# A change to a kernel

A Trainium2 kernel in Tile. Each change is traced through the code before it is run; then its result is given, and at the end why.

## The inputs

From the reference program:

~~~python
D_MODEL = 1024
BATCH = 1
SEQ = 256
DEPTH = 1
CHUNK = 64
EPS = 1e-6
GLA_HEADS = 4
GLA_DK = 128
GLA_DV = 128
GLA_LOWRANK = 16
GLA_TAU = 16.0
GLA_QK = GLA_HEADS * GLA_DK
GLA_V = GLA_HEADS * GLA_DV
SGU_GROUPS = 4
SGU_GROUP_DIM = 128
SGU_BLOCK = 128
SGU_W = SGU_GROUPS * SGU_GROUP_DIM
PEER_HEADS = 8
PEER_DKEY = 256
PEER_NKEYS = 128
PEER_TOPK = 16
PEER_EXPERTS = PEER_NKEYS * PEER_NKEYS
PEER_TOKEN_BLOCK = 128
IN_COLS = (GLA_QK, GLA_QK, GLA_V, GLA_V, GLA_LOWRANK, SGU_W, SGU_W, D_MODEL, D_MODEL)
IN_WIDTH = sum(IN_COLS)
GRID_W = 64
CTX_LEN = 256
RET_HEADS = 4
RET_DK = 256
RET_DV = 512
RET_CHUNK = 128
FOURIER_GROUPS = 4
FOURIER_DG = 256
D_FF = 2816
ROPE_BASE = 10000.0
N_MOD = 9
RET_QK = RET_HEADS * RET_DK
RET_V = RET_HEADS * RET_DV
FOURIER_W = FOURIER_GROUPS * FOURIER_DG
IN_COLS_2 = 2 * RET_QK + 2 * RET_V + FOURIER_W + 2 * D_MODEL
_drawn_inputs = setup_inputs
def setup_inputs(seed=0):
    out = dict(first_inputs(seed))
    for name, value in second_inputs(seed + 1).items():
        if name != "x":
            out[name + "_2"] = value
    return out
def setup_inputs(seed=0):
    import zlib
    import numpy as np
    out = dict(_drawn_inputs(seed))
    spreads = {}
    factors = {'gla_norm_g': 3.865,
     'sgu_ln_g': 6.014,
     'sgu_ln_b': 6.093,
     'sgu_b': 3.85,
     'final_g': 2.771,
     'c_ctx_2': 3.789,
     'b_ada_2': 3.154,
     'norm_ffn1_2': 8.0,
     'norm_mix_2': 8.0,
     'ret_gn_w_2': 25.823,
     'norm_ffn2_2': 31.095,
     'norm_final_2': 8.103}
    for name, (base, spread) in spreads.items():
        noise = np.random.default_rng([zlib.crc32(name.encode()), seed]).standard_normal(out[name].shape)
        drawn = base * np.exp(spread * noise) if base else spread * noise
        out[name] = __import__('jax').numpy.asarray(drawn.astype(out[name].dtype))
    for name, factor in factors.items():
        out[name] = (out[name] * factor).astype(out[name].dtype)
    return out
~~~

## The kernel

This version passes the check below. Parts that the changes do not touch are left out, as marked.

~~~python
from contextlib import ExitStack
import numpy as np
import concourse.bacc as _bacc
import concourse.bass as bass
import concourse.tile as _tile
from concourse import mybir
from concourse._compat import with_exitstack
from concourse.bass_utils import run_bass_kernel_spmd as _run
F32 = mybir.dt.float32
F32R = mybir.dt.float32r
F16 = mybir.dt.float16
U16 = mybir.dt.uint16
# ... lines 13 to 16 left out
P = 128
T = 256
D = 1024
KD = D // P
EPS = 1e-6
NEG = -3.0e38
NFF = 22
# ... lines 24 to 41 left out
        self.nc, self.raw, self.split = nc, raw, split
        self.ahead_raw, self.ahead_split = ahead_raw, ahead_split
        self.row, self.ahead_row, self.row_end = None, 0, 0
        self.late, self.soon = [], []
    def later(self, fn, n=0):
        self.late.append([n, fn])
# ... lines 48 to 50 left out
        fs, self.soon = self.soon, []
# ... lines 52 to 63 left out
    def run(self, items, begin=None):
# ... lines 65 to 89 left out
        for kind, ap, fn in items:
# ... lines 91 to 119 left out
def merge(main, fill, first=0, every=1.0):
    out, k, acc = [], 0, 0.0
    n = 0
    for it in main:
# ... lines 124 to 135 left out
def over(a, at, last, b):
    at = {n: list(x) for n, x in at.items()}
    total, done = sum(c for c, _ in b), 0.0
# ... lines 139 to 142 left out
    for i, it in enumerate(a):
# ... lines 144 to 148 left out
    for i, it in enumerate(a):
# ... lines 150 to 156 left out
def body(ctx, tc, I, out):
    nc = tc.nc
    act, dve, pe, pool = nc.scalar, nc.vector, nc.tensor, nc.gpsimd
    const = ctx.enter_context(tc.tile_pool(name="const", bufs=1))
# ... lines 161 to 166 left out
    em = Emit(nc, rawp, splp, RAW, 3)
    def bankA():
        return psA.tile([P, 512], F32, name="acc", tag="acc")
    def bankB():
        return psB.tile([P, 512], F32, name="wk", tag="wk")
# ... lines 172 to 176 left out
    def table(func):
        act.activation(out=dummy, in_=one, func=func)
    vec = const.tile([P, NVEC], F32, name="vec")
    modx = const.tile([P, 72], F32, name="modx")
# ... lines 181 to 194 left out
    NSCR = {"pa": 6, "pb": 3, "pd": 4}
    def scr(wk, shape=(P, 512)):
        return wk.tile(list(shape), F32, name="scr", tag="scr", bufs=NSCR[wk.name])
    def ones_sum(qs, bank=bankB):
        ps = bank()
# ... lines 200 to 212 left out
    def parts(x, gain, y, wk, ready=None, pairs=range(4)):
# ... lines 214 to 225 left out
        def squares():
            for p in pairs:
                qs.append(scr(wk))
                act.activation(out=qs[-1], in_=x[:, 2 * p:2 * p + 2, :].rearrange("p a t -> p (a t)"), func=AF.Square)
        return his, lows, squares, qs
    def parts_of(x, gain, y, wk, ready, then=None):
        his, lows, squares, qs = parts(x, gain, y, wk, ready)
        his()
        lows()
        em.later(lambda: (table(AF.Sqrt), squares()))
        if then is not None:
            em.later(then)
        return qs
    def mm3s(ps, sp, xh, xl, width):
        for k in ORDER:
            sl = slice(k * P, k * P + P)
            for (hi, lo), o in zip(sp, ps):
                pe.matmul(o, hi[:, sl], xh[:, k, :width], start=k == ORDER[0], stop=False)
                pe.matmul(o, lo[:, sl], xh[:, k, :width], start=False, stop=False)
        for k in ORDER:
            sl = slice(k * P, k * P + P)
            for (hi, lo), o in zip(sp, ps):
                pe.matmul(o, hi[:, sl], xl[:, k, :width], start=False, stop=k == ORDER[-1])
    def late_norm(x, r, gain, n, of, when, shift=None, lag=1):
        def f(d):
            hi, lo = n()
            t = of(d)
            dve.scalar_tensor_tensor(out=t, in0=x[:, d, :], scalar=gain[:, d:d + 1], in1=r, op0=ALU.mult, op1=ALU.mult)
            if shift is None:
                em.later(lambda: act.copy(hi[:, d, :], t))
                em.later(lambda: dve.tensor_tensor(out=lo[:, d, :], in0=t, in1=hi[:, d, :], op=ALU.subtract), lag)
                return
            sh = shift[:, d:d + 1]
            em.later(lambda: act.activation(out=hi[:, d, :], in_=t, func=AF.Identity, bias=sh))
            em.later(lambda: dve.scalar_tensor_tensor(out=lo[:, d, :], in0=t, scalar=sh, in1=hi[:, d, :],
                                                      op0=ALU.add, op1=ALU.subtract), lag)
        for d in range(KD):
            if when is None:
                f(d)
            else:
                em.later(lambda d=d: f(d), when[d])
    def shift_parts(c0, y):
        sh = modx[:, c0:c0 + 8].unsqueeze(2).to_broadcast([P, KD, 2])
        act.copy(y[0][:, :, T:T + 2], sh)
        dve.tensor_tensor(out=y[1][:, :, T:T + 2], in0=sh, in1=y[0][:, :, T:T + 2], op=ALU.subtract)
    def root(ps, scale=1.0 / D, bias=None):
        r = npool.tile([P, T], F32, name="rr", tag="rr", bufs=1)
        act.activation(out=r, in_=ps[:, :T], func=AF.Sqrt, bias=(eps if bias is None else bias)[:, 0:1], scale=scale)
        return r
    def unit_y(ap, y, evac, bank, width=T + 2):
        def fn(hi, lo):
            ps = bank()
            chunks(ps[:, :width], hi, lo, y(), width, ORDER)
            em.later(lambda: evac(ps))
        return ("w", ap, fn)
    def shifted(ps, wk):
        c = wk.tile([P, 1], F32, name="dc", tag="dc", bufs=4)
        dve.tensor_copy(c, ps[:, T:T + 1])
        return c
    def npair(pl, tag, width=T):
        full = T + 2 if pl is npool else T
        hi = pl.tile([P, KD, full], F32R, name=tag + "hi", tag=tag + "hi")
        lo = pl.tile([P, KD, full], F32R, name=tag + "lo", tag=tag + "lo")
        return hi[:, :, :width], lo[:, :, :width]
    def apair():
        return [npool.tile([P, T], F32R, name=n, tag=n, bufs=2) for n in ("ah", "al")]
    def split(src, hi, lo):
        act.copy(hi, src)
        dve.tensor_tensor(out=lo, in0=src, in1=hi, op=ALU.subtract)
# ... lines 295 to 297 left out
    def chunks(o, hi, lo, x, width, order=range(KD)):
        xh, xl = x
        for k in order:
            sl = slice(k * P, k * P + P)
            mm3(o, hi[:, sl], lo[:, sl], xh[:, k, :width], xl[:, k, :width], k == order[0], k == order[-1])
    def fm(ap, x, evac, bank=bankB):
        def fn(hi, lo):
            ps = bank()
            chunks(ps[:, :T], hi, lo, x(), T)
            em.later(lambda: evac(ps))
        return ("w", ap, fn)
    def tm(aps, xs, evac, bank):
        box = {}
        items = []
        for u in range(4):
            def fn(hi, lo, u=u):
                if u == 0:
                    box["ps"] = [[bank() for _ in range(2)] for _ in xs]
                for kk in range(2):
                    k = 2 * u + kk
                    sl = slice(kk * 512, kk * 512 + 512)
                    for i, x in enumerate(xs):
                        xh, xl = x()
                        for t in range(2):
                            ts = slice(t * P, t * P + P)
                            o = box["ps"][i][t]
                            pe.matmul(o, xh[:, k, ts], hi[:, sl], start=k == 0, stop=False)
                            pe.matmul(o, xh[:, k, ts], lo[:, sl], start=False, stop=False)
                            pe.matmul(o, xl[:, k, ts], hi[:, sl], start=False, stop=k == KD - 1)
                if u == 3:
                    for i in range(len(xs)):
                        for t in range(2):
                            em.later(lambda i=i, t=t: evac(i, t, box["ps"][i][t]))
            items.append(("w", aps[u], fn))
        return items
    class Acc:
        def __init__(self, bank=bankA):
            self.b, self.bank = None, bank
        def step(self, hi, lo, xh, xl, first, last):
            if first:
                self.b = [self.bank() for _ in range(4)]
            for d in range(KD):
                sl = slice(d * P, d * P + P)
                o = self.b[d // 2][:, (d % 2) * T:(d % 2) * T + T]
                mm3(o, hi[:, sl], lo[:, sl], xh, xl, first and d % 2 == 0, last and d % 2 == 1)
        def o(self, d):
            return self.b[d // 2][:, (d % 2) * T:(d % 2) * T + T]
    def gate_y(pa_, pb_, wk):
        ca, cb = shifted(pa_, wk), shifted(pb_, wk)
        s = wk.tile([P, T], F32, name="xs", tag="xs", bufs=2)
        u = E_["p"].tile([P, T], F32, name="nn", tag="nn", bufs=3)
        dve.tensor_tensor(out=s, in0=pa_[:, :T], in1=E_["r"], op=ALU.mult)
        dve.tensor_tensor(out=u, in0=pb_[:, :T], in1=E_["r"], op=ALU.mult)
        def silu():
            act.activation(out=s, in_=s, func=AF.Silu, bias=ca)
# ... lines 353 to 418 stand in the diff
        def gate_c(j):
            ps = hold.pop(("c", j))
# ... lines 421 to 487 stand in the diff
    A = ExitStack()
    pa = A.enter_context(tc.tile_pool(name="pa", bufs=1))
    hst = A.enter_context(tc.tile_pool(name="hst0", bufs=1))
    x0 = hst.tile([P, KD, T], F32, name="x0")
    nc.sync.dma_start(out=x0[:, 0:4, :], in_=I["x"][:, 0:4, :])
    act.dma_start(out=vec, in_=I["vec"])
    ones = const.tile([P, P], F32, name="ones")
    dve.memset(ones, 1.0)
    warm = bankB()
# ... lines 497 to 499 left out
    def load_cs(queue, *ns):
        for n in ns or range(2):
            queue.dma_start(out=K["cs"][n], in_=I["cc"][n].partition_broadcast(P))
    def silu_cs():
        for n in range(2):
            act.activation(out=K["cs"][n], in_=K["cs"][n], func=AF.Silu)
# ... lines 506 to 531 left out
    pool.dma_start(out=wgu, in_=I["wgu"])
# ... lines 533 to 535 left out
    def load_rest():
        for nm in rows:
            nc.sync.dma_start(out=rows[nm], in_=I[nm].partition_broadcast(P))
        nc.sync.dma_start(out=wsT, in_=I["wsT"])
        for n in range(2):
            nc.sync.dma_start(out=kT[n], in_=I[("k1", "k2")[n]])
    n1 = npair(npool, "n")
    def begin(fetch):
        his, lows, squares, S["q"] = parts(x0, V("norm1_g"), Y1(), pa)
        em.ahead_raw, em.ahead_split = 1, 0
        fetch()
        nc.sync.dma_start(out=x0[:, 4:8, :], in_=I["x"][:, 4:8, :])
        em.ahead_raw = RAW
# ... lines 549 to 554 left out
        em.ahead_split = 3
        em.later(lambda: (squares(), qsum(S["q"])))
        em.later(norm1, 2)
    def norm1():
        S["r"] = root(ones_sum(S["q"][:1], bankA))
        dve.reciprocal(out=S["r"], in_=S["r"])
        late_norm(x0, S["r"], V("norm1_g"), lambda: n1, lambda d: scr(pa)[:, :T], [0, 0, 1, 1, 2, 2, 3, 3])
# ... lines 562 to 564 left out
    pool.dma_start(out=dr, in_=I["decay"].partition_broadcast(P))
    lg = const.tile([P, 8], F32, name="lg")
    def mask_w():
# ... lines 568 to 584 left out
    def ev_tm(dst):
        def f(i, t, ps):
            act.copy(dst[:, t, :], ps)
# ... lines 588 to 595 left out
    def ev_r(j):
        def f(ps):
            dve.tensor_tensor(out=silr[:, j, :], in0=ps[:, :T], in1=S["r"], op=ALU.mult)
            em.later(lambda: act.activation(out=silr[:, j, :], in_=silr[:, j, :], func=AF.Silu))
# ... lines 600 to 610 left out
    def gla_z():
        b = [bankB() for _ in range(2)]
# ... lines 613 to 633 left out
    def gla_k(t):
        def f():
            ps = bankB()
            pe.matmul(ps, maskL, la[:, t, :], start=True, stop=True)
            def g():
                e = scr(pa)
                act.activation(out=e, in_=ps, func=AF.Exp)
                dve.tensor_tensor(out=ktm[:, t, :], in0=e, in1=ktm[:, t, :], op=ALU.mult)
            em.later(g)
        return ("e", None, f)
    def gla_dec():
        ps = bankB()
# ... lines 646 to 650 left out
    def gla_kv(c):
# ... lines 652 to 669 left out
    def gla_o(p):
        def f():
            ps = bankB()
            for hh in range(2):
                h = 2 * p + hh
                for c in range(4):
                    pe.matmul(ps[:, hh * T + c * 64:hh * T + c * 64 + 64], S["st", c][:, h, :],
                              qT[:, h, c * 64:c * 64 + 64], start=True, stop=True)
            o = pa.tile([P, 2, T], F32, name="go", tag="go", bufs=2)
            sq = scr(pa)
            def g():
                act.copy(o.rearrange("p a t -> p (a t)"), ps)
                act.activation(out=sq, in_=ps, func=AF.Square)
            em.later(g)
            S["go", p] = (o, sq)
        return ("e", None, f)
    def gla_n():
        ps = bankB()
# ... lines 688 to 699 left out
    def gla_r(p):
        def f():
            dg = scr(pa, (P, 4, P))
            for n in range(4):
                dve.tensor_scalar(out=dg[:, n, :], in0=ident, scalar1=S["gr"][:, 4 * p + n:4 * p + n + 1], scalar2=None,
                                  op0=ALU.mult)
            def g():
                S["gb", p] = bankA()
                pe.matmul(S["gb", p], ones, dg.rearrange("p n t -> p (n t)"), start=True, stop=True)
            em.later(g, 1)
        return ("e", None, f)
    def gla_y(p):
        def f():
            o, r = S["go", p][0], S["gb", p]
            dve.tensor_tensor(out=o.rearrange("p a t -> p (a t)"), in0=o.rearrange("p a t -> p (a t)"), in1=r,
                              op=ALU.mult)
            for hh in range(2):
                h = 2 * p + hh
                dve.scalar_tensor_tensor(out=o[:, hh, :], in0=o[:, hh, :], scalar=V("gla_norm_g")[:, h:h + 1],
                                         in1=silr[:, h, :], op0=ALU.mult, op1=ALU.mult)
            split(o, ya[0][:, 2 * p:2 * p + 2, :], ya[1][:, 2 * p:2 * p + 2, :])
        return ("e", None, f)
    vn = pa.tile([P, 2, 512], F32, name="vn")
    def sgu_st():
# ... lines 724 to 734 left out
    def sgu_ln(t):
        def f():
            mv, sd = S["mv", t], S["sd", t]
            dve.reciprocal(out=sd[:, 1:2], in_=sd[:, 0:1])
            n = scr(pa)
            dve.scalar_tensor_tensor(out=mv[:, 1:2], in0=mv[:, 0:1], scalar=-1.0, in1=sd[:, 1:2],
                                     op0=ALU.mult, op1=ALU.mult)
            act.activation(out=n, in_=gsv[:, t, :], func=AF.Identity, scale=sd[:, 1:2], bias=mv[:, 1:2])
            dve.tensor_tensor(out=n, in0=n, in1=rows["sgu_ln_g"], op=ALU.mult)
            dve.tensor_tensor(out=vn[:, t, :], in0=n, in1=rows["sgu_ln_b"], op=ALU.add)
        return ("e", None, f)
    def sgu_mix(p):
        def f():
            ps = bankB()
            for gg in range(2):
                g = 2 * p + gg
                for b in range(2):
                    c0 = gg * T + b * P
                    pe.matmul(ps[:, c0:c0 + P], vn[:, b, g * P:g * P + P], wsT[:, g, :], start=True, stop=True)
            def h():
                m = scr(pa, (P, 2, 2, P))
                bs = rows["sgu_b"].rearrange("p (g i) -> p g i", g=4)[:, 2 * p:2 * p + 2, :]
                dve.tensor_tensor(out=m, in0=ps.rearrange("p (g b i) -> p g b i", g=2, b=2),
                                  in1=bs.unsqueeze(2).to_broadcast([P, 2, 2, P]), op=ALU.add)
                y = m.rearrange("p g b i -> p g (b i)")
                dve.tensor_tensor(out=y, in0=y, in1=gsu[:, 2 * p:2 * p + 2, :], op=ALU.mult)
                em.later(lambda: split(y, yb[0][:, 2 * p:2 * p + 2, :], yb[1][:, 2 * p:2 * p + 2, :]))
            em.later(h)
        return ("e", None, f)
    def ev_gelu_tm(i, t, ps):
        act.activation(out=gsv[:, t, :], in_=ps, func=AF.Gelu_apprx_tanh)
    w1 = I["w1"]
    evsu = ev_act(gsu, AF.Gelu_apprx_tanh)
    evga, evgb = ev_act(sga, AF.Tanh, 0.5), ev_act(sgb, AF.Tanh, 0.5)
    def first_unit(hi, lo):
        ps, (yh, yl) = bankA(), Y1()
        for ks in (ORDER[:4], ORDER[4:]):
            for k in ks:
                for x in (yh, yl):
                    pe.matmul(ps[:, :T], hi[:, k * P:k * P + P], x[:, k, :], start=x is yh and k == ORDER[0], stop=False)
# ... lines 775 to 778 left out
    units += [unit_y(w1[9 + j], Y1, lambda ps, j=j: em.later(lambda: ev_q(j)(ps), 2 - j) if j < 3 else ev_q(j)(ps),
                     bankA if j < 3 else bankB, T) for j in range(1, 4)]
    units += [unit_y(w1[4], Y1, ev_alr, bankB, T)]
    units += [unit_y(w1[21 + j], Y1, ev_r(j), bankB, T) for j in range(4)]
    units += tm(w1[0:4], [X1], ev_tm(ktm), bankA) + tm(w1[5:9], [X1], ev_tm(vtm), bankA)
    units += tm(w1[13:17], [X1], ev_gelu_tm, bankA) + [fm(w1[17 + j], X1, evsu(j)) for j in range(4)]
    units += [fm(w1[25 + j], X1, evga(j)) for j in range(8)] + [fm(w1[33 + j], X1, evgb(j)) for j in range(8)]
    mh = pa.tile([P, KD, T], F32R, name="mh")
    ml = pa.tile([P, KD, T], F32R, name="ml")
    def branch(u, y, is_b):
        def fn(hi, lo):
            ps = bankB()
# ... lines 791 to 797 left out
            def g():
# ... lines 799 to 801 left out
                else:
# ... lines 803 to 806 left out
                    em.later(lambda: split_half(t, mh[:, j2, :], ml[:, j2, :]))
            em.later(g)
        return fn
    wb = [("w", I["wb"][u], branch(u, yb, True)) for u in range(4)]
    units += wb + [("w", I["wa"][u], branch(u, ya, False)) for u in range(4)]
    accw = Acc()
    hres = x0
    def wout(k):
        def fn(hi, lo):
            accw.step(hi, lo, mh[:, k, :], ml[:, k, :], k == 0, k == KD - 1)
            if k == KD - 1:
                wdone()
        return fn
# ... lines 820 to 824 left out
    def norm2():
        S["r"] = root(ones_sum(S["q"][:1]))
        table(AF.Gelu_apprx_tanh)
        dve.reciprocal(out=S["r"], in_=S["r"])
        hT["n2"] = npair(npool, "n")
        late_norm(hres, S["r"], V("norm2_g"), X2, lambda d: hres[:, d, :], [0, 0, 0, 0, 0, 1, 1, 1])
    units += [("w", I["wo"][k], wout(k)) for k in range(KD)]
# ... lines 832 to 841 stand in the diff
                dve.tensor_tensor_reduce(out=K["junk"] if w else raw, in0=raw, in1=K["cs"][w], scale=1.0,
                                         scalar=V("b_ada_2")[:, j:j + 1], op0=ALU.mult, op1=ALU.add,
                                         accum_out=dst[:, j:j + 1])
            if j < 40:
                dot(modc, 1)
                em.later(lambda: dot(modx, 0), 1)
            else:
                dot(modx, 0)
        return ("r", I["ada"][j], fn)
    adas = [ada(j) for j in range(72)]
    items = []
    for n, u in enumerate(units):
        items += at.get(n, []) + [u]
        if n in ADA_A:
            items.append(adas[ADA_A.index(n)])
    B = {}
# ... lines 858 to 879 left out
    def ctx_norm(name, c0, x, qs, n):
        st = {}
        def a():
# ... lines 883 to 886 left out
            for j, q in enumerate(st["q"]):
                act.activation(out=q, in_=x()[:, 2 * j:2 * j + 2, :].rearrange("p a t -> p (a t)"), func=AF.Square)
        def b(func):
            st["r"] = root(ones_sum(st["q"][:1]))
            table(func)
            dve.reciprocal(out=st["r"], in_=st["r"])
        def c(when):
            late_norm(x(), st["r"], st["g"], n, lambda d: x()[:, d, :], when, modc[:, c0:c0 + 8], 0)
        return a, lambda: qsum(st["q"]), b, c
    def ev_qc(j):
        def f(ps):
            q = B["p"].tile([P, T], F32, name="qc", tag="qc", bufs=3)
            act.copy(q, ps[:, :T])
            B["qc", j] = q
        return f
    def score(j):
        def f():
            q = B.pop(("qc", j))
            ps = bankA()
            for t in range(2):
                pe.matmul(ps[:, t * P:t * P + P], q[:, t * P:t * P + P], kT[j % 2], start=True, stop=True)
            def g():
                for t in range(2):
                    act.copy(B["s", j % 2, t][:, j // 2, :], ps[:, t * P:t * P + P])
            em.soon.append(g)
        return ("e", None, f)
    def top16(which, width):
        rep = [B["p"].tile([P, width], F32, name=f"rep{width}", tag=f"rep{width}", bufs=2) for _ in which]
# ... lines 915 to 1076 left out
    def q_bank(n):
        if n == len(S["qb"]):
            S["qb"].append(bankA() if n < 4 else bankB())
        return S["qb"][n]
    def first_units(sp):
        ps = [q_bank(n) for n in range(2)]
        mm3s([p[:, :T] for p in ps], sp, *Y1(), T)
        em.later(norm2, 1)
    def early_q(j):
        n, a = [(n, js.index(j)) for n, js in enumerate(QB) if j in js][0]
        return unit_y(I["wq"][j], Y1, lambda ps: None, lambda: q_bank(n)[:, a * T:a * T + T], T)
    NQ = 2 * len(QB)
    items += [("w", list(I["wq"][0:2]), first_units)] + [early_q(j) for j in range(2, NQ - 1)]
# ... lines 1090 to 1092 left out
    for j in range(NQ, 16):
# ... lines 1094 to 1096 left out
        if j > NQ and j % 2 == 0:
            items.append(topk(0, (j - NQ) // 2 - 1))
        items.append(fm(I["wq"][j], X2, ev_qc(j)))
# ... lines 1100 to 1111 left out
    for g in range(T // NG):
        for n, it in enumerate(gbuild(0, g)):
            gb.setdefault(GB0 + g * GB1 // 31 + 2 * n, []).append(it)
    for b in range(2):
        gb[GB0 + GB1 + 3 + b] = [E(lambda b=b: ready(b, B["G", 0][:, b, :]))]
# ... lines 1117 to 1134 left out
    def load_ctx(n):
        pool.dma_start(out=part(40 + 4 * n, 4), in_=I["ctx"][:, 4 * n:4 * n + 4, :])
    def load_rows():
        em.rows(lambda n: flat(part(28 + 4 * (n % 3), 4)), 2, ADA_C)
    accp = Acc()
    def ready(b, a):
        ah, al = apair()
        split(a, ah, al)
        C["a", b] = (ah, al)
    def ready1(b):
# ... lines 1145 to 1148 left out
        elif n + 8 < 32:
# ... lines 1150 to 1153 left out
    def expert_v(b):
        def fn(hi, lo):
            ah, al = C.pop(("a", b))
            accp.step(hi, lo, ah, al, b == 0, b == P - 1)
            if b == P - 1:
                done_c()
            elif b < 62:
                em.soon.append(lambda: ready(b + 2, B["G", 0][:, b + 2, :]))
            elif b < P - 2:
                em.soon.append(lambda: ready1(b + 2))
        return fn
    E_ = {}
    Ex = ExitStack()
    def open_pd():
        Gx.close()
        Sx.close()
        pd = Ex.enter_context(tc.tile_pool(name="pd", bufs=1))
        E_["p"] = pd
        E_["x"] = pd.tile([P, KD, T], F32, name="x")
        h1 = pd.tile([P, KD, T], F32, name="h1")
        E_["h1"] = h1
        pool.dma_start(out=h1, in_=hD)
# ... lines 1176 to 1190 left out
    def done_c():
        pd, x, h1, fg = E_["p"], E_["x"], E_["h1"], V("final_g")
        def add(d):
            dve.tensor_tensor(out=h1[:, d, :], in0=accp.o(d), in1=h1[:, d, :], op=ALU.add)
        E_["q"] = parts_of(h1, E_["g"], E_["y"], pd, add)
    def rest_c():
        pd, x, h1, qs, fg = E_["p"], E_["x"], E_["h1"], E_["q"], V("final_g")
        ps = bankA()
        for k in range(KD):
            pe.matmul(ps[:, :T], E_["w"][:, k, :], qs[k // 2][:, (k % 2) * T:(k % 2) * T + T], start=k == 0,
                      stop=k == KD - 1)
# ... lines 1202 to 1208 stand in the diff
        def sum_x():
            s1 = ones_sum(qs[:1])
            E_["r1"] = scr(pd)[:, :T]
            act.activation(out=E_["r1"], in_=s1[:, :T], func=AF.Sqrt, bias=eps[:, 0:1], scale=1.0 / D)
            table(AF.Silu)
        def x_c(d):
            dve.scalar_tensor_tensor(out=x[:, d, :], in0=h1[:, d, :], scalar=fg[:, d:d + 1], in1=E_["r1"],
# ... lines 1216 to 1220 left out
        for n, f in enumerate(steps):
            em.later(f, 2 * n + 8)
    def ev(b):
        return ("w", I["pv"][b], expert_v(b))
    first = []
# ... lines 1226 to 1232 stand in the diff
             50: lambda: load_early(5), 52: lambda: load_ctx(0), 54: lambda: load_ctx(1), 55: silu_cs,
             56: lambda: load_early(6), 58: lambda: load_early(7), 60: load_rows}
    for b in range(64):
        if b == 44:
            first.append(E(open_rows))
        first += [ev(b)]
        first += places.get(b, [])
        if b in loads:
            first.append(E(loads[b]))
# ... lines 1242 to 1247 left out
    steps = [[a] for a in adas[n:ADA_C]] + [[("e", None, f)] for f in (
        lambda: (nc_pair(), table(AF.Sqrt), nca()), ncq, lambda: em.later(lambda: ncb(AF.Silu)),
        lambda: em.later(lambda: ncc([0, 1, 2, 3, 4, 5, 6, 7])))]
    items += [("e", None, open_c)] + first + [("e", None, Cgx.close)]
    for i, u in enumerate(second):
        items.append(u)
        if i > 1 and i % 3 == 0 and steps:
            items += steps.pop(0)
    assert not steps
    items += [("e", None, em.flush), ("e", None, open_pd), ev(P - 2), ev(P - 1)]
    def gain_of(pl, name, c0):
        g = pl.tile([P, KD], F32, name="gain", tag="gain", bufs=3)
        dve.scalar_tensor_tensor(out=g, in0=modx[:, c0:c0 + 8], scalar=1.0, in1=V(name), op0=ALU.add, op1=ALU.mult)
        return g
    def half_gate(c0, factor):
        hg = E_["p"].tile([P, KD], F32, name="hg", tag="hg", bufs=2)
        dve.tensor_scalar(out=hg, in0=modx[:, c0:c0 + 8], scalar1=factor, scalar2=None, op0=ALU.mult)
        return hg
    def add_to_x(acc, hg):
        x = E_["x"]
        def add(d):
            dve.scalar_tensor_tensor(out=x[:, d, :], in0=acc.o(d), scalar=hg[:, d:d + 1], in1=x[:, d, :],
                                     op0=ALU.mult, op1=ALU.add)
        return add
    def x_prep(name, c0, g0, factor, y):
        E_["hg"] = half_gate(g0, factor)
        E_["g"] = gain_of(E_["p"], name, c0 + 8)
        E_["y"] = y()
# ... lines 1276 to 1287 stand in the diff
    Mx, Kx, Ax = ExitStack(), ExitStack(), ExitStack()
    def open_d():
        M["p"] = Mx.enter_context(tc.tile_pool(name="pm", bufs=1))
        M["ctx"] = M["p"].tile([P, KD, T], F32, name="ctx", tag="cx", bufs=1)
# ... lines 1292 to 1305 stand in the diff
            E_["r"] = root(ones_sum(E_["q"][:1], bankA))
            table(func)
            dve.reciprocal(out=E_["r"], in_=E_["r"])
        em.later(f, 3)
    def f1_done(acc):
        x = E_["x"]
        add = add_to_x(acc, E_["hg"])
        for d in ORDER:
            add(d)
        def squares():
            table(AF.Sqrt)
            E_["q"] = [scr(E_["p"]) for _ in range(4)]
            for j, q in enumerate(E_["q"]):
                act.activation(out=q, in_=flat(x[:, 2 * j:2 * j + 2, :]), func=AF.Square)
            x_sums(AF.Exp)
        def norm():
# ... lines 1322 to 1334 stand in the diff
        return M["nc"]
    def ctx_done():
        hg = E_["p"].tile([P, KD], F32, name="hgc")
        dve.tensor_scalar(out=hg, in0=modc[:, 16:24], scalar1=0.5, scalar2=None, op0=ALU.mult)
        for d in ORDER:
            dve.scalar_tensor_tensor(out=M["ctx"][:, d, :], in0=accc.o(d), scalar=hg[:, d:d + 1],
                                     in1=M["ctx"][:, d, :], op0=ALU.mult, op1=ALU.add)
        M["nc"] = [y[:, :, :T] for y in ypair()]
        a, q, b, c = ctx_norm("norm_mix_2", 24, lambda: M["ctx"], lambda: [scr(E_["p"]) for _ in range(4)], XC)
        em.later(lambda: (table(AF.Sqrt), a()))
        em.later(q, 1)
        em.later(lambda: (b(AF.Exp), c(range(KD))), 3)
    def open_k():
        E_["fx"].close()
        ps = Mx.enter_context(tc.tile_pool(name="psg", bufs=1))
# ... lines 1350 to 1360 left out
        pool.dma_start(out=M["rope"], in_=I["tab"][:, 0:2 * T].rearrange("p (a t) -> p a t", a=2))
        E_["fx"] = ExitStack()
        E_["fp"] = E_["fx"].enter_context(tc.tile_pool(name="pe", bufs=1))
# ... lines 1364 to 1382 left out
    def dist_x():
        pf = E_["fp"]
# ... lines 1385 to 1392 left out
    def dist_c():
        w = E_["fp"].tile([P, 2, 384], F32, name="dw", tag="dw", bufs=1)
# ... lines 1395 to 1408 left out
    def decay_c(h):
        if h % 2 == 0:
            M["de"] = E_["fp"].tile([P, 2, 384], F32, name="de", tag="dk" if h else "dx", bufs=1)
# ... lines 1412 to 1414 left out
    def qk(h, which):
        def rot(ps):
            M["ps"] = ps
        def rot2(ps1):
# ... lines 1419 to 1421 left out
            t = [scr(pd, (P, 2, T)) for _ in range(2)]
# ... lines 1423 to 1428 left out
            em.later(lambda: split(u, *dst))
        def both(n, f):
            def fn(hi, lo):
                ps = bankB()
                chunks(ps[:, T:], hi, lo, XC(), T)
                chunks(ps[:, :T], hi, lo, XN(), T)
                em.later(lambda: (f(ps), split(ps[:, T:], *[m[:, n, :] for m in M["kc"]])))
            return ("w", I["wqk"][8 + 2 * h + n], fn)
        if which:
            return [both(0, rot), both(1, rot2)]
        return [fm(I["wqk"][2 * h], XN, rot), fm(I["wqk"][2 * h + 1], XN, rot2)]
    def ev_v(i, t, ps):
        hi, lo = M["vc" if i else "vx"]
# ... lines 1442 to 1448 left out
    def gunit(h, j):
        def ev(ps):
            act.activation(out=E_["h1"][:, 4 * (h % 2) + j, :], in_=ps[:, :T], func=AF.Silu)
            if j == 3:
                table(AF.Sqrt)
        return fm(I["wg"][4 * h + j], XN, ev)
# ... lines 1455 to 1475 left out
    def att_o(h):
        def f():
# ... lines 1478 to 1481 left out
            for p in range(2):
# ... lines 1483 to 1493 left out
                for cc in range(2):
                    c = 2 * p + cc
                    dve.scalar_tensor_tensor(out=n[:, cc, :], in0=ps[:, cc * T:cc * T + T],
                                             scalar=V("ret_gn_w_2")[:, 4 * h + c:4 * h + c + 1],
                                             in1=E_["h1"][:, 4 * (h % 2) + c, :], op0=ALU.mult, op1=ALU.mult)
                ns.append(n)
                if s is None:
# ... lines 1501 to 1506 left out
    def att_n(h):
        def f():
            ns, s = M.pop(("o", h))
            pd = E_["p"]
            p2 = bankB()
# ... lines 1512 to 1520 left out
    def att_y(h):
        def f():
            yh, yl = M["y"][h]
            for p, n in enumerate(M.pop(("n", h))):
                em.later(lambda p=p, n=n: split(n, yh[:, 2 * p:2 * p + 2, :], yl[:, 2 * p:2 * p + 2, :]), p)
        return ("e", None, f)
    accr = Acc()
    def pret(h, c):
        def fn(hi, lo):
            yh, yl = M["y"][h]
            k = 4 * h + c
            accr.step(hi, lo, yh[:, c, :], yl[:, c, :], k == 0, k == 15)
            def times(d):
                dve.scalar_tensor_tensor(out=M["sga"][:, d, :], in0=M["sga"][:, d, :], scalar=1.0,
                                         in1=accr.o(d), op0=ALU.add, op1=ALU.mult)
            if k == 15:
                for d in range(KD):
                    em.later(lambda d=d: times(d), d // 2)
        return fn
    def ev_f(g):
        def f(i, t, ps):
            act.copy(M["f"][:, t, g * 512:g * 512 + 512], ps)
        return f
    def open_four():
# ... lines 1545 to 1550 left out
        pool.dma_start(out=M["csl"], in_=I["tab"][:, 512:1028].rearrange("p (a t) -> p a t", a=2))
        pool.dma_start(out=M["cd"], in_=I["tab"][:, 1028:1796].rearrange("p (s a t) -> p s a t", s=3, a=2))
        M["fo"] = npair(po, "fo")
        M["m"] = npair(po, "m")
    def four1(g, a):
        def f():
            ps = bankB()
# ... lines 1558 to 1562 left out
            em.soon.append(lambda: act.copy(q, ps[:, 0:258]))
        return ("e", None, f)
    def four2(g):
        def f():
            ps = bankB()
# ... lines 1568 to 1574 left out
            def parts():
# ... lines 1576 to 1580 left out
                (em.late_now if g == 3 else em.later)(lambda: split(o, M["fo"][0][:, 2 * g:2 * g + 2, :], M["fo"][1][:, 2 * g:2 * g + 2, :]))
            em.soon += [lambda: act.copy(q, ps[:, 258:387]), parts]
# ... lines 1583 to 1591 left out
    accm = Acc()
    def mixout(k):
        def fn(hi, lo):
            if k == KD - 3:
                x_prep("norm_ffn2_2", 48, 40, 1.0, lambda: npair(npool, "n", T + 2))
            accm.step(hi, lo, M["m"][0][:, k, :], M["m"][1][:, k, :], k == 0, k == KD - 1)
            if k == KD - 1:
                x_parts(accm)
        return fn
    def open_f2():
        Kx.close()
        Mx.close()
        E_["fp"] = E_["fx"].enter_context(tc.tile_pool(name="pf2", bufs=1))
    def f2_done(acc):
        x, pd, gf = E_["x"], E_["p"], V("norm_final_2")
        add = add_to_x(acc, E_["hg"])
        qs = []
        for p in range(4):
            add(2 * p + 1)
            add(2 * p)
            qs.append(scr(pd))
# ... lines 1613 to 1619 left out
            c = slice(2 * p, 2 * p + 2)
            dve.tensor_tensor(out=x[:, c, :], in0=x[:, c, :], in1=r.unsqueeze(1).to_broadcast([P, 2, T]), op=ALU.mult)
            (nc.sync if p % 2 == 0 else act).dma_start(out=out[:, c, :], in_=x[:, c, :])
    def f2_prep():
# ... lines 1624 to 1634 stand in the diff
    items += f1 + [("e", None, open_k)]
    items += [fm(I["wga"][j], XN, ev_gate("sga", j), bankA if j < 4 else bankB) for j in range(8)]
    items += [fm(I["wgf"][j], XN, ev_gate("sgf", j), bankB if j < 6 else bankA) for j in range(8)]
    items.append(("e", None, open_f))
    for g in range(2):
        items += tm(I["wf"][4 * g:4 * g + 4], [XN], ev_f(g), bankB if g else bankA)
    pr = [[("w", I["pr"][4 * h + c], pret(h, c)) for c in range(4)] for h in range(4)]
    left = []
    for h in range(4):
        g = [gunit(h, j) for j in range(4)]
        v = tm(I["wv"][4 * h:4 * h + 4], [XN, XC], ev_v, bankA)
# ... lines 1646 to 1651 left out
    items += [("e", None, open_four)] + pr[2][:2] + [four1(0, 0), four1(0, 1)] + pr[2][2:3]
    items += [four1(1, 0), four1(1, 1), four2(0)] + pr[2][3:] + [four1(2, 0), four1(2, 1), four2(1)] + pr[3][:2]
    items += [four1(3, 0), four1(3, 1), four2(2)] + pr[3][2:3]
    items += [four2(3)] + pr[3][3:]
# ... lines 1656 to 1662 stand in the diff
    Ex.close()
def _cols(w):
    c = w.shape[1] // P
    return w.reshape(KD, P, c, P).transpose(2, 1, 0, 3).reshape(c, P, 1024)
# ... lines 1667 to 1686 left out
def _arrays(x):
# ... lines 1688 to 1697 left out
    w2 = x["w_in_2"][0]
    eo = np.concatenate([h * 256 + np.concatenate([np.arange(0, 256, 2), np.arange(1, 256, 2)]) for h in range(4)])
    fr = np.concatenate([g * 256 + np.concatenate([np.arange(129), np.arange(255, 128, -1)]) for g in range(4)])
    a = {
        "x": x["x"][0].reshape(T, KD, P).transpose(2, 1, 0),
        "ctx": x["ctx_2"][0].reshape(T, KD, P).transpose(2, 1, 0),
        "cc": np.concatenate([x["c_2"], x["c_ctx_2"][None]], 0),
        "vec": np.concatenate([_fmv(x[n].reshape(-1)) for n, _ in VEC], 1),
# ... lines 1706 to 1717 left out
        "f13a": _cols(x["w13_ffn1_2"][0]), "f2a": x["w2_ffn1_2"][0].reshape(NFF, P, D),
        "f13b": _cols(x["w13_ffn2_2"][0]), "f2b": x["w2_ffn2_2"][0].reshape(NFF, P, D),
        "wqk": np.concatenate([_cols(w2[:, 0:1024][:, eo]), _cols(w2[:, 1024:2048][:, eo])], 0),
        "wv": _moving(w2[:, 2048:4096]), "wg": _cols(w2[:, 4096:6144]),
        "wf": _moving(w2[:, 6144:7168]), "wga": _cols(w2[:, 7168:8192]), "wgf": _cols(w2[:, 8192:9216]),
# ... lines 1723 to 1739 left out
~~~

## The check

Each version is built for the chip and then run in the instruction-level simulator with its race detector on. The run must end, and the outputs must be finite and agree with the reference within bounds. A version can fail by a data race, a semaphore race, a deadlock, NaN or inf, wrong values, a read of memory that it has not written, or a refusal by the build. The simulator fills memory that was never written with NaN and refuses most reads of bytes that still belong to an earlier tile. Tile gives a tile its slot at its first write; tiles of one tag take their slots in the order in which the code first writes them, while other ready work may be reordered; a deadlock over slots is found when the kernel is built. The race detector takes semaphore waits and drains, with what follows from them, as order. Queue order serves between TensorE's matmuls and transposes, except in the row-tile case below; on another engine it does not order a compute instruction's write after an earlier compute instruction's read, whatever the distance. It also counts as data races, when nothing orders them, two engines on one PSUM bank and 32-partition quadrant, reads included; two matmuls from different row tiles of one tiling mode into one bank and quadrant; and two Pool instructions in which different Q7 cores both read or both write the same 16 partitions, the cores being counted from each operand's start partition. A wait on an engine's compute instruction covers its earlier compute instructions. Most reads of SBUF or PSUM bytes last written under another tensor's name are refused, padding included.

## Change 1, to the kernel above

~~~diff
--- before.py
+++ after.py
@@ -353,66 +353,7 @@
         def prod():
             dve.scalar_tensor_tensor(out=s, in0=u, scalar=cb[:, 0:1], in1=s, op0=ALU.add, op1=ALU.mult)
         return s, silu, prod
-    def ffn(w13, w2, x, wk, done, rest):
-        acc = Acc()
-        hold = {}
-        items = []
-        W = T + 2
-        def gate(j):
-            s, silu, prod = gate_y(hold.pop(("ps", j, 0)), hold.pop(("ps", j, 1)), wk())
-            def low():
-                hold["m", j] = apair()
-                split(s, *hold["m", j])
-            if j < 2:
-                silu()
-                em.later(prod, 1)
-                em.later(low, 1)
-            else:
-                hold["low", j] = low
-                if j == NFF - 1:
-                    silu()
-                    prod()
-                else:
-                    em.later(silu)
-                    em.later(prod, 1)
-        def bank(j, half):
-            hold["ps", j, half] = bankA() if j == 2 else bankB()
-            return hold["ps", j, half][:, :W]
-        def up0(sp):
-            ps = [bank(0, n) for n in range(2)]
-            mm3s(ps, sp, *x(), W)
-        def up(j, half):
-            def fn(hi, lo):
-                chunks(bank(j, half), hi, lo, x(), W)
-                if half == 0:
-                    em.later(lambda: gate(j))
-            return fn
-        def down(j):
-            def fn(hi, lo):
-                mh, ml = hold.pop(("m", j))
-                acc.step(hi, lo, mh, ml, j == 0, j == NFF - 1)
-                f = hold.pop(("low", j + 2), None)
-                if f is not None and j + 2 == NFF - 1:
-                    em.soon.append(f)
-                elif f is not None:
-                    em.later(f, 1)
-                if j == NFF - 1:
-                    done(acc)
-            return fn
-        def begun():
-            rest()
-            em.later(lambda: gate(0), 1)
-        items += [("w", [w13[0], w13[NFF]], up0), ("e", None, begun)]
-        for j in range(1, NFF):
-            items.append(("w", w13[NFF + j], up(j, 1)))
-            items.append(("w", w13[j], up(j, 0)))
-            if 2 < j < NFF - 1:
-                for n in (0, 1) if j == 3 else (j - 2,):
-                    items.append(("w", w2[n], down(n)))
-        for n in range(3):
-            items.append(("w", w2[NFF - 3 + n], down(NFF - 3 + n)))
-        return items
-    def ffn_both(w13, w2, y, nx, nc_, mc, wk, done, rest):
+    def ffn(w13, w2, y, nx, wk, done, rest, early, ctx=None, mc=None):
         acc = Acc()
         hold = {}
         items = []
@@ -421,67 +362,94 @@
             s = wk().tile([P, T], F32, name="cs", tag="cs", bufs=1)
             act.activation(out=s, in_=ps[:, 0:T], func=AF.Silu)
             dve.tensor_tensor(out=s, in0=s, in1=ps[:, T:], op=ALU.mult)
-            em.later(lambda: split(s, *[m[:, j, :] for m in mc()]))
+            em.later(lambda: split(s, *mc(j)))
         def gate(j):
             pa_, pb_ = hold.pop(("ps", j, 0)), hold.pop(("ps", j, 1))
+            both = ctx is not None and j >= early
+            if j < early:
+                s, silu, prod = gate_y(pa_, pb_, wk())
+            else:
+                w = 2 * T if both else T
+                f = wk().tile([P, w], F32, name="s2", tag="s2", bufs=2)
+                s = f[:, :T]
+                def silu():
+                    act.activation(out=f, in_=pa_[:, :w], func=AF.Silu)
+                def prod():
+                    dve.tensor_tensor(out=f, in0=f, in1=pb_[:, :w], op=ALU.mult)
+            def low():
+                hold["m", j] = apair()
+                split(s, *hold["m", j])
+                if both:
+                    split(f[:, T:], *mc(j))
             if j < 2:
-                s, silu, prod = gate_y(pa_, pb_, wk())
+                silu()
+                em.later(prod, 0 if ctx is not None else 1)
+                em.later(low, 1)
+                return
+            hold["low", j] = low
+            if ctx is not None or j == NFF - 1:
                 silu()
                 prod()
             else:
-                s2 = wk().tile([P, 2, T], F32, name="s2", tag="s2", bufs=2)
-                f = s2.rearrange("p a t -> p (a t)")
-                act.activation(out=f, in_=pa_, func=AF.Silu)
-                dve.tensor_tensor(out=f, in0=f, in1=pb_, op=ALU.mult)
-                s = s2[:, 0, :]
-            def low():
-                hold["m", j] = apair()
-                split(s, *hold["m", j])
-                if j >= 2:
-                    split(s2[:, 1, :], *[m[:, j, :] for m in mc()])
-            em.later(low)
+                em.later(silu)
+                em.later(prod, 1)
+        def bank(j, half):
+            if ctx is None:
+                return bankA() if j == 2 else bankB()
+            return bankA() if j == half == 1 else bankB()
         def up0(sp):
-            c = hold["c", 0] = bankB()
-            for n, (hi, lo) in enumerate(sp):
-                chunks(c[:, n * T:n * T + T], hi, lo, nc_(), T)
-            ps = [bankB() for _ in sp]
+            if ctx is not None:
+                c = hold["c", 0] = bankB()
+                for n, (hi, lo) in enumerate(sp):
+                    chunks(c[:, n * T:n * T + T], hi, lo, ctx(), T)
+            ps = [bank(0, n) for n in range(2)]
             hold["ps", 0, 0], hold["ps", 0, 1] = ps
             mm3s([p[:, :T + 2] for p in ps], sp, *y(), T + 2)
-            em.later(lambda: gate_c(0))
+            if ctx is not None:
+                em.later(lambda: gate_c(0))
         def up(j, half):
             def fn(hi, lo):
-                ps = hold["ps", j, half] = bankA() if j == half == 1 else bankB()
-                if j == 1:
-                    if half == 1:
-                        hold["c", 1] = bankA()
-                    chunks(hold["c", 1][:, half * T:half * T + T], hi, lo, nc_(), T)
+                ps = hold["ps", j, half] = bank(j, half)
+                if j >= early:
+                    w = T if ctx is None else 2 * T
+                    chunks(ps[:, :w], hi, lo, nx(), w)
+                else:
+                    if ctx is not None:
+                        if half == 1:
+                            hold["c", j] = bankA()
+                        chunks(hold["c", j][:, half * T:half * T + T], hi, lo, ctx(), T)
                     chunks(ps[:, :T + 2], hi, lo, y(), T + 2)
-                else:
-                    chunks(ps[:, T:], hi, lo, nc_(), T)
-                    chunks(ps[:, :T], hi, lo, nx(), T)
                 if half == 0:
-                    if j == 1:
-                        em.later(lambda: gate_c(1))
+                    if j < early and ctx is not None:
+                        em.later(lambda: gate_c(j))
                     em.later(lambda: gate(j))
             return fn
         def down(j):
             def fn(hi, lo):
                 mh, ml = hold.pop(("m", j))
                 acc.step(hi, lo, mh, ml, j == 0, j == NFF - 1)
+                f = hold.pop(("low", j + 2), None)
+                if f is not None and ctx is None and j + 2 == NFF - 1:
+                    em.soon.append(f)
+                elif f is not None:
+                    em.later(f, 0 if ctx is not None else 1)
                 if j == NFF - 1:
                     done(acc)
             return fn
         def begun():
             rest()
-            em.later(lambda: gate(0))
+            em.later(lambda: gate(0), 0 if ctx is not None else 1)
         items += [("w", [w13[0], w13[NFF]], up0), ("e", None, begun)]
         for j in range(1, NFF):
             items.append(("w", w13[NFF + j], up(j, 1)))
             items.append(("w", w13[j], up(j, 0)))
-            if j > 1:
+            if ctx is not None and j > 1:
                 items.append(("w", w2[j - 2], down(j - 2)))
-        for n in range(2):
-            items.append(("w", w2[NFF - 2 + n], down(NFF - 2 + n)))
+            elif 2 < j < NFF - 1:
+                for n in (0, 1) if j == 3 else (j - 2,):
+                    items.append(("w", w2[n], down(n)))
+        for n in range(NFF - 2 if ctx is not None else NFF - 3, NFF):
+            items.append(("w", w2[n], down(n)))
         return items
     hT = {}
     S = {}
@@ -832,10 +800,11 @@
     E = lambda f: ("e", None, f)
     def first_rows():
         em.rows(lambda n: pa.tile([P, 1024], F32, name="row", tag="row", bufs=2), 2, len(ADA_A))
-    at = {7: [E(load_rest)], 20: [E(mask_w), gla_kv(0)], 3: [E(lambda: load_cs(act, 0))], 5: [E(lambda: load_cs(act, 1))], 9: [E(silu_cs)], 10: [E(gla_z)],
-          12: [E(first_rows)], 15: [gla_k(1)], 17: [gla_k(0)], 18: [E(gla_dec)], 21: [gla_kv(1)],
-          22: [gla_kv(2)], 23: [gla_kv(3)], 26: [E(sgu_st), gla_o(0), gla_o(1)], 29: [E(gla_n)], 30: [sgu_ln(0)],
-          31: [sgu_ln(1)], 33: [gla_r(0)], 34: [sgu_mix(0), sgu_mix(1)], 37: [gla_r(1)], 39: [gla_y(0)], 42: [gla_y(1)]}
+    at = {3: [E(lambda: load_cs(act, 0))], 5: [E(lambda: load_cs(act, 1))], 7: [E(load_rest)], 9: [E(silu_cs)],
+          10: [E(gla_z)], 12: [E(first_rows)], 15: [gla_k(1)], 17: [gla_k(0)], 18: [E(gla_dec)],
+          20: [E(mask_w), gla_kv(0)], 21: [gla_kv(1)], 22: [gla_kv(2)], 23: [gla_kv(3)],
+          26: [E(sgu_st), gla_o(0), gla_o(1)], 29: [E(gla_n)], 30: [sgu_ln(0)], 31: [sgu_ln(1)], 33: [gla_r(0)],
+          34: [sgu_mix(0), sgu_mix(1)], 37: [gla_r(1)], 39: [gla_y(0)], 42: [gla_y(1)]}
     def ada(j):
         def fn(raw):
             def dot(dst, w):
@@ -1202,7 +1171,13 @@
         E_["r"] = root(ps, bias=eps2)
         table(AF.Silu)
         dve.reciprocal(out=E_["r"], in_=E_["r"])
-        late_norm(h1, E_["r"], E_["g"], NX, lambda d: x[:, d, :], None, modx[:, 0:8], 0)
+        late_norm(h1, E_["r"], E_["g"], lambda: [m[:, :, 0:T] for m in NX()], lambda d: x[:, d, :], None,
+                  modx[:, 0:8], 0)
+        def ctx_too(n):
+            for m in range(2):
+                act.copy(NX()[m][:, 4 * n:4 * n + 4, T:], B["n"][m][:, 4 * n:4 * n + 4, :])
+        for n in range(2):
+            em.later(lambda n=n: ctx_too(n), n)
         em.later(silu_cs, 2)
         def add(a, b):
             dve.tensor_tensor(out=qs[a], in0=qs[a], in1=qs[b], op=ALU.add)
@@ -1226,7 +1201,7 @@
     places = {}
     for g in range(T // NG):
         for n, it in enumerate(gbuild(1, g)):
-            places.setdefault(58 * g // 31 + 2 * n, []).append(it)
+            places.setdefault((58 * g + 30) // 31 + 2 * n, []).append(it)
     places[60].append(E(lambda: em.later(lambda: gated(0))))
     loads = {36: lambda: load_early(0), 38: lambda: load_early(1), 40: lambda: load_early(2),
              42: lambda: load_early(3), 44: lambda: load_cs(pool, 0), 46: lambda: load_cs(pool, 1), 48: lambda: load_early(4),
@@ -1276,12 +1251,17 @@
         shift_parts(c0, E_["y"])
     def x_parts(acc):
         E_["q"] = parts_of(E_["x"], E_["g"], E_["y"], E_["p"], add_to_x(acc, E_["hg"]), lambda: qsum(E_["q"]))
-    def x_rest(func=AF.Silu):
+    def rest_f2():
         def f():
             E_["r"] = root(ones_sum(E_["q"][:1], bankA))
-            table(func)
+            table(AF.Silu)
             dve.reciprocal(out=E_["r"], in_=E_["r"])
+        def norm():
+            E_["nx"] = [E_["fp"].tile([P, KD, T], F32R, name=n) for n in ("nxh", "nxl")]
+            late_norm(E_["x"], E_["r"], E_["g"], NX, lambda d: E_["h1"][:, d, :],
+                      [0, 0, 0, 1, 1, 1, 2, 2], modx[:, 48:56])
         em.later(f)
+        em.later(norm, 1)
     def XN():
         return E_["n"]
     M = {}
@@ -1292,14 +1272,18 @@
         pool.dma_start(out=M["ctx"], in_=I["ctx"])
         E_["fx"] = ExitStack()
         fp = E_["fp"] = E_["fx"].enter_context(tc.tile_pool(name="pf", bufs=1))
-        M["mc"] = [fp.tile([P, NFF, T], F32R, name=n) for n in ("mch", "mcl")]
-        E_["nx"] = [fp.tile([P, KD, T], F32R, name=n) for n in ("nxh", "nxl")]
+        M["mc"] = [fp.tile([P, NFF - KD, T], F32R, name=n) for n in ("mch", "mcl")]
+        E_["nx"] = [fp.tile([P, KD, 2 * T], F32R, name=n) for n in ("nxh", "nxl")]
         K["cs"] = [fp.tile([P, 1024], F32, name=n) for n in ("csx2", "csc2")]
         K["junk"] = fp.tile([P, 1024], F32, name="junk2")
         load_cs(pool)
         em.rows(lambda n: fp.tile([P, 1024], F32, name="row", tag="row", bufs=3), 3, 72)
     def NX():
         return E_["nx"]
+    def mc(j):
+        t, c = (B["n"], j - 2) if j in MCN else (M["mc"], j if j < 2 else j - KD)
+        return [m[:, c, :] for m in t]
+    MCN = range(2, 2 + KD)
     def x_sums(func):
         em.later(lambda: qsum(E_["q"]))
         def f():
@@ -1322,13 +1306,13 @@
             E_["n"] = npair(npool, "n")
             late_norm(x, E_["r"], E_["g"], XN, lambda d: scr(E_["p"])[:, :T], range(KD), modx[:, 24:32])
         em.later(squares, 1)
-        em.later(norm, 6)
+        em.later(norm, 9)
     accc = Acc(bankB)
+    DC = [*MCN] + [j for j in range(NFF) if j not in MCN]
     def down_c(j):
         def fn(hi, lo):
-            mh, ml = M["mc"]
-            accc.step(hi, lo, mh[:, j, :], ml[:, j, :], j == 0, j == NFF - 1)
-            if j == NFF - 1:
+            accc.step(hi, lo, *mc(j), j == DC[0], j == DC[-1])
+            if j == DC[-1]:
                 ctx_done()
         return ("w", I["f2a"][j], fn)
     def XC():
@@ -1624,11 +1608,11 @@
         table(AF.Sqrt)
         E_["hg"] = half_gate(64, 0.5)
     YN = lambda: E_["y"]
-    f1 = ffn_both(I["f13a"], I["f2a"], YN, NX, lambda: B["n"], lambda: M["mc"], lambda: E_["fp"], f1_done, rest_c)
+    f1 = ffn(I["f13a"], I["f2a"], YN, NX, lambda: E_["fp"], f1_done, rest_c, 2, lambda: B["n"], mc)
     def x_gain(name, c0, g0, factor):
         E_["hg"] = half_gate(g0, factor)
         E_["g"] = gain_of(E_["p"], name, c0 + 8)
-    f1 += [down_c(j) for j in range(NFF)]
+    f1 += [down_c(j) for j in DC]
     f1[8:-3] = spread(f1[8:-3], adas[ADA_C:])
     i = [n for n, it in enumerate(f1) if it[0] == "w"][-NFF - 2]
     f1[i:i] = [("e", None, lambda: x_gain("norm_mix_2", 24, 16, 0.5))]
@@ -1656,7 +1640,7 @@
     items += [fm(I["pf"][j], lambda: M["fo"], ev_four(j)) for j in range(8)]
     items += [("w", I["wo2"][k], mixout(k)) for k in range(8)]
     items.append(("e", None, open_f2))
-    items += ffn(I["f13b"], I["f2b"], YN, lambda: E_["fp"], f2_done, x_rest)
+    items += ffn(I["f13b"], I["f2b"], YN, NX, lambda: E_["fp"], f2_done, rest_f2, 4)
     items[-2:-2] = [("e", None, f2_prep)]
     em.run(items, begin)
     E_["fx"].close()
~~~

### Trace

1. Hunks, in diff order.
- `ffn` and `ffn_both` become one `ffn(..., early, ctx, mc)`. It touches tags `s2`, `xs`, `cs`, `ah`/`al`, the `bankA`/`bankB` choice, and `hold["low", j]`.
- The `at` dict is reordered.
- `rest_c` writes only the first T columns of NX, and the new `ctx_too` copies `B["n"]` into columns T to 2T.
- `places` start slots are rounded up.
- `x_rest` becomes `rest_f2`, which makes `nxh`/`nxl` in `pf2` and uses `h1` as scratch.
- `mch`/`mcl` shrink to 14 columns and `nx` widens to 2T.
- `mc(j)` stores j=2..9 in `B["n"]`. `DC` reorders `down_c`, and `norm` moves from 6 to 9.
- The calls change: f1 gets early 2, f2 gets early 4.

2. The `at` dict. Keys 3, 5, 7, 9, 10, 12, 15, 17, 18, 20 to 23, 26, 29, 30, 31, 33, 34, 37, 39 and 42 carry the same lists in both versions. Nothing moves.

3. Does `hold["low", j]` exist when f1's `down(j-2)` pops it? The order is `up(j,1)`, `up(j,0)`, `down(j-2)`, and `gate(j)` is queued with `em.later` by `up(j,0)`. The old `ffn` had the same adjacency: at j=4 `up(4,0)` was followed by `down(2)`, which popped `("low", 4)`. A miss there would have left `("m", 4)` absent and raised a KeyError in `down(4)`. So a zero-delay entry fires before the next unit. For j=2, `down(0)` finds low(2) and emits it before `up(3,1)`, well before `down(2)`. For j=21, `down(19)` finds it, and `down(21)` comes two units later.

4. m(0) and m(1) in f1. `gate(0)` is at delay 0 after `begun` and its low at delay 1. `down(0)` follows `up(1,1)`, `up(1,0)`, `up(2,1)`, `up(2,0)`, so m(0) is ready. `gate(1)` follows `up(1,0)`, its low is at delay 1, and `down(1)` comes after the two units of j=3. `apair` has 2 buffers. low(2) is emitted after `down(0)` read the first pair, and its slot is free then.

5. `s2` with bufs=2. f(j) is last read in low(j), which is emitted after `down(j-2)`. f(j+2) is first written in `gate(j+2)`, after `up(j+2,0)`. low(2) precedes gate(4), so there is no slot cycle. In f2, low(4) is queued at delay 1 from `down(2)`, and gate(6) is more than three units on.

6. PSUM in f1. The banks match the old ones: c0, ps00 and ps01 from B; at j=1 half 1 ps from A then c1 from A; the rest from B. For j≥2 one chain writes `ps[:, :512]`: 512 fp32 is exactly one 2 KiB bank, with one start. The Trainium skill's PSUM page sets that limit. `silu` takes pa_[:, :512] on ScalarE and `prod` reads only one PSUM input on VectorE, pb_. Legal.

7. PSUM in f2 for j≥4. pa_ and pb_ now stay held until the delayed `silu` and `prod`, where `gate_y` emptied them at once. `gate(j)` fires before `down(j-2)`, silu before `up(j+1,1)`, prod one unit later. `up(j+2,1)` comes after that. At most two pairs from B overlap, two banks each. Line 1078's `bankA() if n < 4` and `Acc(bankB)`, which takes four B banks, show that four exist in each. gate(21) runs silu and prod immediately. No cycle forms.

8. Is NX complete before `up(2,1)`? Counting u0 = up0, that read is u3. `late_norm` with `when=None` queues hi and lo at delay 0, and `ctx_too(0)` and `ctx_too(1)` sit at delays 0 and 1, so the last copy is emitted before u3. The slices `[:, :, 0:T]` and `T:` cover all 512 columns. The copy goes from F32R to F32R, so values hold. It needs `B["n"]` to be 256 wide; `nc_pair` is left out, and `npair` returns `[:, :, :width]` with T by default.

9. Does storing j=2..9 in `B["n"]` overwrite inputs still needed? The reads of `B["n"]` are up0, both halves of j=1, and `ctx_too`. low(2), emitted after `down(0)`, is the first overwrite, and all those reads are earlier in the code. Tile orders the write after them with waits. From j=2 on, context comes from NX. Indices: 2→0, 9→7; M["mc"] 0, 1, then 10→2, 21→13, within 14.

10. `DC` = 2..9, 0, 1, 10..21, each once. Start at j=2, stop at 21, and `I["f2a"][j]` is matched to `mc(j)`. The final element still calls `ctx_done`. The list lengths are unchanged (66 + 22), so the `x_gain` position and `spread` land as before.

11. `norm` at 9. `E_["n"] = npair(npool, "n")` probably takes the slot of `B["n"]`, whose allocation is unseen. The eight readers of `B["n"]` are the first eight `down_c` units, so delay 9 falls after them if units alone are counted. If rows count too, the new tile's first write merely waits for `down_c` reads, and those matmuls do not depend on it. The last column is queued near 9+7+2=18, before 22 units end. `rr` (bufs=1) is read until about 16; `ctx_done` calls `root` later.

12. f2's NX. `f` is at delay 0 and `norm` at 1, so norm is emitted around u2. The last `late_norm` step at 2 gives about u5, hi u6, lo u7. The units are u1 to u6 for j=1..3, u7 and u8 for down 0 and 1, and u9 = `up(4,1)`, the first read. The margin is one to two units. The shift `modx[:, 48:56]` equals c0=48 in `x_prep`, and the gain `E_["g"]` survives `f2_prep`, as far as printed. `E_["x"]` is untouched until `f2_done`. `h1` was last the retention gates, read in `att_o`.

13. Space. In `pf`, mc falls from 45056 to 28672 bytes and nx rises from 16384 to 32768: net zero. `pf2` gains 16384 + 2048, after `Kx` and `Mx` close and release at least `ctx` and the attention buffers. The full total cannot be formed.

14. `places`. Starts become ceil(58g/31) if 32 groups apply: 0, 2, 4, 6, ..., 57, 58. The maximum stays 58, so `places[60]` still exists. A one-step gap moves from g=0/1 to g=30/31, with the same number of groups in flight (at most two). The last group's slots are unchanged, so `gated(0)` sees the same final items.

15. Weighing. No fault was found. The riskiest new access is the overwrite of `B["n"]` by `mc(2..9)`. It is closed by `chunks(ps[:, :w], hi, lo, nx(), w)` for j≥early, with `ctx_too` emitted earlier. Unseen lines (`nc_pair`, the Emit counters) leave some doubt. The forecast is a pass.

Verdict before the run: it passes the check (chance of passing: 86 in 100).

### Result

The version passed the check.

## Why change 1 passed

A near version read memory that it had not written, or went out of bounds:

~~~text
RuntimeError: Attempt to read data for sbuf tensor nxl_21412 (id: 2630) accessed memory that's potentially conflicting with
  - y23_19721 (line 1357, id: 2439)
~~~

From that version to this one:

~~~diff
--- before.py
+++ after.py
@@ -1259,7 +1259,8 @@
         def norm():
             E_["nx"] = [E_["fp"].tile([P, KD, T], F32R, name=n) for n in ("nxh", "nxl")]
-            late_norm(E_["x"], E_["r"], E_["g"], NX, lambda d: E_["h1"][:, d, :], range(KD), modx[:, 48:56])
+            late_norm(E_["x"], E_["r"], E_["g"], NX, lambda d: E_["h1"][:, d, :],
+                      [0, 0, 0, 1, 1, 1, 2, 2], modx[:, 48:56])
         em.later(f)
-        em.later(norm, 2)
+        em.later(norm, 1)
     def XN():
         return E_["n"]
~~~

The weak place is the second feed-forward. `rest_f2` creates `nxh`/`nxl` late, and `chunks(ps[:, :w], hi, lo, nx(), w)` reads all eight blocks at `up(4, 1)`, because early is 4. After `up0` come six up units (j=1 to 3), `down(0)` and `down(1)`, so this read is the ninth unit.

Here `em.later(norm, 1)` and `[0, 0, 0, 1, 1, 1, 2, 2]` put the last step 3 waits on. Adding lag 1 and some queue steps still leaves it before unit nine. In the near version, `em.later(norm, 2)` and `range(KD)` give 2+7=9, plus lag 1 for the `lo` write, which is at or past the read.

Its message names a read of `nxl` whose bytes still conflict with `y23`, an earlier tile. The unwritten blocks are likely the later ones, since those are written latest; the message names no index. Tile orders a read only after writes already emitted, so code order decides. The rule that such bytes may not be read comes from the check and the message; the margin comes from the code. The counters inside `Emit` are not printed, so the exact unit is likely, not shown.

On a chip. No chip run of this version is shown, and a pass in the simulator leaves that open.

The trace in hindsight. The forecast was right. Step 12 decided it: eight units before the first read as the ninth, with the last `lo` write near u7; the recount agrees. A line number in step 7 is off, as `bankA() if n < 4` stands on line 1079, not 1078. Step 15 called the overwrite of `B["n"]` "the riskiest new access"; the near version's run shows the `nx` read in the second feed-forward was tighter. Steps 3, 8, 11 and 12 rested on `Emit` counters left out; steps 8 and 11 also guessed at `nc_pair`, and step 13's total could not be formed. The pass settles those doubts for this build only.

To carry over. When a normalised tile is filled by delayed callbacks while other units run, add the start delay, the largest per-block delay, the lag and one queue step for each callback in the chain, and compare the sum with the number of units before the first full read.
